# A change to a kernel

A Trainium2 kernel in Tile for eight cores. Each change is traced through the code before it is run; then its result is given, and at the end why.

## The inputs

From the reference program:

~~~python
D_MODEL = 2048
BATCH = 1
SEQ = 1024
DEPTH = 1
MIX_WIDTH = D_MODEL
LRU_WIDTH = MIX_WIDTH // 2
LRU_BLOCKS = 8
LRU_BLOCK_DIM = LRU_WIDTH // LRU_BLOCKS
CONV_WIDTH = 4
LRU_C = 8.0
ATT_WIDTH = MIX_WIDTH - LRU_WIDTH
ATT_HEADS = 8
HEAD_DIM = ATT_WIDTH // ATT_HEADS
KV_LATENT = 256
IDX_HEADS = 16
IDX_DIM = 64
INDEX_TOPK = 256
Q_BLOCK = 128
REL_BUCKETS = 32
REL_MAX_DIST = 128
EPS = 1e-6
IN_SIZES = (
    LRU_WIDTH,
    LRU_WIDTH,
    ATT_HEADS * HEAD_DIM,
    KV_LATENT,
    ATT_WIDTH,
    IDX_HEADS * IDX_DIM,
    IDX_DIM,
    IDX_HEADS,
)
IN_COLS = sum(IN_SIZES)
IN_SPLITS = tuple(int(v) for v in np.cumsum(IN_SIZES)[:-1])
kernel_name = "hymba_rglru_dsa_hybrid"
_drawn_inputs = setup_float32
def setup_float32(seed: int = 0) -> dict:
    key = jax.random.key(0)
    ks = jax.random.split(key, 20)
    f32 = jnp.float32
    nrm = lambda k, shape, scale: jax.random.normal(k, shape, f32) * scale
    a0 = jax.random.uniform(ks[9], (DEPTH, LRU_WIDTH), f32, 0.9, 0.999)
    s0 = a0 ** (1.0 / LRU_C)
    lam = jnp.log(s0) - jnp.log1p(-s0)
    return {
        "x": nrm(ks[0], (BATCH, SEQ, D_MODEL), 1.0),
        "norm_g": 1.0 + nrm(ks[1], (DEPTH, D_MODEL), 0.02),
        "w_in": nrm(ks[2], (DEPTH, D_MODEL, IN_COLS), D_MODEL ** -0.5),
        "conv_w": nrm(ks[3], (DEPTH, CONV_WIDTH, LRU_WIDTH), CONV_WIDTH ** -0.5),
        "conv_b": nrm(ks[4], (DEPTH, LRU_WIDTH), 0.01),
        "lru_wa": nrm(ks[5], (DEPTH, LRU_BLOCKS, LRU_BLOCK_DIM, LRU_BLOCK_DIM), LRU_BLOCK_DIM ** -0.5),
        "lru_ba": nrm(ks[6], (DEPTH, LRU_WIDTH), 0.01),
        "lru_wx": nrm(ks[7], (DEPTH, LRU_BLOCKS, LRU_BLOCK_DIM, LRU_BLOCK_DIM), LRU_BLOCK_DIM ** -0.5),
        "lru_bx": nrm(ks[8], (DEPTH, LRU_WIDTH), 0.01),
        "lru_lambda": lam,
        "ckv_norm_g": 1.0 + nrm(ks[10], (DEPTH, KV_LATENT), 0.02),
        "idx_k_norm_g": 1.0 + nrm(ks[11], (DEPTH, IDX_DIM), 0.02),
        "idx_k_norm_b": nrm(ks[12], (DEPTH, IDX_DIM), 0.01),
        "w_uk": nrm(ks[13], (DEPTH, ATT_HEADS, HEAD_DIM, KV_LATENT), HEAD_DIM ** -0.5),
        "w_uv": nrm(ks[14], (DEPTH, ATT_HEADS, KV_LATENT, HEAD_DIM), KV_LATENT ** -0.5),
        "w_out": nrm(ks[15], (DEPTH, MIX_WIDTH, D_MODEL), MIX_WIDTH ** -0.5),
        "rel_bias": nrm(ks[16], (REL_BUCKETS, ATT_HEADS), 0.5),
        "final_norm_g": 1.0 + nrm(ks[17], (D_MODEL,), 0.02),
    }
def setup_float32(seed=0):
    import zlib
    import numpy as np
    out = dict(_drawn_inputs(seed))
    spreads = {}
    factors = {'norm_g': 4.841,
     'conv_b': 10.77,
     'lru_ba': 64.0,
     'lru_bx': 64.0,
     'ckv_norm_g': 8.0,
     'idx_k_norm_g': 8.0,
     'idx_k_norm_b': 8.0,
     'final_norm_g': 8.002}
    for name, (base, spread) in spreads.items():
        noise = np.random.default_rng([zlib.crc32(name.encode()), seed]).standard_normal(out[name].shape)
        drawn = base * np.exp(spread * noise) if base else spread * noise
        out[name] = __import__('jax').numpy.asarray(drawn.astype(out[name].dtype))
    for name, factor in factors.items():
        out[name] = (out[name] * factor).astype(out[name].dtype)
    return out
def setup_inputs():
    return {k: jnp.asarray(v).astype(jnp.bfloat16) for k, v in setup_float32(0).items()}
~~~

## The kernel

This version passes the check below.

~~~python
import math
from contextlib import ExitStack
import ml_dtypes
import numpy as np
import concourse.bass as bass
from concourse.replica_groups import get_cc_xor_peer_info
from concourse import mybir
F32 = mybir.dt.float32
BF = mybir.dt.bfloat16
H16 = mybir.dt.float16
A = mybir.AluOpType
ACT = mybir.ActivationFunctionType
NEG = -1.0e30
EPS = 1e-6
S, D, K16 = 1024, 2048, 16
TOPK = 256
PLAN = ((1, 1), (2, 0), (2, 0), (2, 1), (1, 1), (2, 1))
NS2 = 4
NS4 = 6
SHARD = ("core_a", "core_b", "hbm")
def input_shard_spec():
    return {
        "conv_w": (None, None, SHARD),
        "conv_b": (None, SHARD),
        "lru_wa": (None, SHARD, None, None),
        "lru_ba": (None, SHARD),
        "lru_wx": (None, SHARD, None, None),
        "lru_bx": (None, SHARD),
        "lru_lambda": (None, SHARD),
    }
def _t5_bucket(dist):
    n = np.maximum(dist, 0)
    nf = np.maximum(n, 1).astype(np.float32)
    large = 16 + (np.log(nf / np.float32(16)) / np.float32(math.log(8.0)) * np.float32(16)).astype(np.int32)
    return np.where(n < 16, n, np.minimum(large, 31))
def _tables():
    bf = ml_dtypes.bfloat16
    i = np.arange(128)
    tbl = np.zeros((15, 128, 128), np.float32)
    for dlt in range(15):
        dd = dlt - 7
        tbl[dlt] = np.where(8 * (127 - i[None, :]) + dd <= 8 * i[:, None], 0.0, NEG)
    m = np.arange(256)
    oh = np.zeros((32, 15, 256), np.float32)
    for dlt in range(15):
        b = _t5_bucket(8 * (m - 127) - (dlt - 7))
        oh[b, dlt, m] = 1.0
    st = np.zeros((8, 128, 16), np.float32)
    for j in range(8):
        n = (8 * i + j + 1).astype(np.float64)
        st[j, :, 0] = 1.0 / n
        st[j, :, 1] = -np.sqrt(np.maximum(TOPK - 1, 0) / np.maximum(n - TOPK + 1, 1)) - 1e-3
        st[j, :, 2] = np.sqrt(np.maximum(n - TOPK, 0) / TOPK) + 1e-3
        st[j, :, 3] = np.where(n <= TOPK, -1.0e29, 0.0)
    st[:, :, 4:7] = (st[:, :, 2:3] - st[:, :, 1:2]) / 3
    st[:, :, 8:11] = np.arange(1, 4)
    st[:, :, 12:16] = 1024.5 - 2 * TOPK
    st[:, :, 12] = 1024.5 - TOPK
    return tbl.astype(bf), oh.reshape(32, 15 * 256).astype(bf), st
def kernel(tc, ins, outs, dbg=None):
    nc = tc.nc
    pid = nc.partition_id()
    G = [list(range(8))]
    x, w_in = ins["x"][0], ins["w_in"][0]
    out = outs[0][0]
    tbl_np, oh_np, st_np = _tables()
    tbl_d = nc.inline_tensor(tbl_np, name="c_tbl")
    oh_d = nc.inline_tensor(oh_np, name="c_oh")
    st_d = nc.inline_tensor(st_np, name="c_st")
    id_d = nc.inline_tensor(np.eye(128, dtype=np.float32), name="c_id")
    fl_d = nc.inline_tensor(np.ascontiguousarray(np.eye(128, dtype=np.float32)[::-1]), name="c_fl")
    v_d = nc.dram_tensor("v_bias", [8, 8, 256], BF)
    def dump(name, ap):
        if dbg is not None and name in dbg:
            nc.sync.dma_start(out=dbg[name][:, :], in_=ap)
    with ExitStack() as es:
        P = es.enter_context(tc.tile_pool(name="sb", bufs=1))
        PS = es.enter_context(tc.psum_pool(name="ps", bufs=1))
        def t(shape, dt, name, tag=None, bufs=1):
            return P.tile(shape, dt, name=name, tag=tag or name, bufs=bufs)
        def big(name):
            return PS.tile([128, 1024], F32, name=name, tag="big", bufs=2)
        def small(name, shape=(128, 512), dt=F32):
            return PS.tile(list(shape), dt, name=name, tag="small", bufs=4)
        V, AC, PO, TE = nc.vector, nc.scalar, nc.gpsimd, nc.tensor
        xT = t([128, K16, S], BF, "xT", tag="bigA")
        wv = w_in.rearrange("(k p) c -> p k c", p=128)
        x_own = t([128, D], BF, "x_own")
        idf = t([128, 128], F32, "idf")
        flf = t([128, 128], F32, "flf")
        flh = t([128, 128], H16, "flh")
        flb = t([128, 128], BF, "flb")
        g16 = t([16, 128], BF, "g16")
        rows8 = t([8, 128], BF, "rows8")
        cb = t([128, 8, 128], BF, "cb")
        st = t([128, 16], F32, "st")
        oh = t([32, 2048], BF, "oh", tag="acc")
        relb = t([32, 8], BF, "relb")
        gck = t([128, 256], BF, "gck")
        gik = t([128, 2, 64], BF, "gik")
        bik = t([128, 2, 64], BF, "bik")
        wax = t([128, 2, 128], BF, "wax")
        w_uk = t([128, 8, 256], BF, "w_uk")
        w_uv = t([128, 8, 2, 128], BF, "w_uv")
        k_src = t([128, 256], BF, "k_src")
        k_all = t([128, 8, 256], BF, "k_all")
        rr_src = t([128, 128], F32, "rr_src")
        rr_il = t([128, 8, 128], F32, "rr_all")
        qi_src = t([128, 8, 2, 128], BF, "qi_src", tag="qix", bufs=2)
        qi_all = t([128, 8, 2, 128], BF, "qi_all", tag="qix", bufs=2)
        c_src = t([128, 512], H16, "c_src")
        c_all = t([128, 8, 512], H16, "c_all")
        q_src = t([128, 8, 128], H16, "q_src", tag="s2", bufs=NS2)
        q_all = t([128, 8, 128], H16, "q_all")
        gb_src = t([128, 8, 128], H16, "gb_src", tag="s2", bufs=NS2)
        gb_all = t([128, 8, 128], H16, "gb_all")
        ya_src = t([128, 8, 128], H16, "ya_src", tag="s2", bufs=NS2)
        ya_all = t([128, 8, 128], H16, "ya_all")
        idh = t([128, 128], H16, "idh")
        idb = t([128, 128], BF, "idb")
        ones = t([128, 128], F32, "ones")
        nhalf = t([128, 2], F32, "nhalf")
        phalf = t([128, 1], F32, "phalf")
        gT = t([128, 16], F32, "gT")
        lru_s = t([128, 8], F32, "lru_s")
        hba = t([128, 2], F32, "hba")
        sp4 = t([128, 1], F32, "sp4")
        nsp4 = t([128, 1], F32, "nsp4")
        Wlo = t([128, K16, 208], BF, "Wlo", tag="Wlo")
        junk = t([128, D], BF, "junk", tag="o4")
        wA = [t([128, 4, 464], BF, f"wA{c}", tag="s4w", bufs=16) for c in range(4)]
        W16 = [t([128, 4, 464], H16, f"W16_{c}", tag="s4w", bufs=16) for c in range(4)]
        wB = [t([128, K16, 128], BF, f"wB{n}", tag="s4w", bufs=16) for n in range(4)]
        xg = xT[:].bitcast(H16)
        SY = nc.sync
        E = mybir.EngineType
        with tc.manual_schedule(engines={E.PE, E.DVE, E.Activation, E.Pool, E.SP}):
            PO.dma_start(out=g16[:], in_=ins["norm_g"][0].rearrange("(k p) -> k p", p=128))
            PO.dma_start(out=idf[:], in_=id_d[:, :])
            PO.dma_start(out=flf[:], in_=fl_d[:, :])
            PO.dma_start(out=rows8[0:4, :], in_=ins["conv_w"][0])
            PO.dma_start(out=rows8[4:5, :], in_=ins["conv_b"][:, :])
            PO.dma_start(out=rows8[5:6, :], in_=ins["lru_ba"][:, :])
            PO.dma_start(out=rows8[6:7, :], in_=ins["lru_bx"][:, :])
            PO.dma_start(out=rows8[7:8, :], in_=ins["lru_lambda"][:, :])
            def load_xT(k):
                SY.dma_start_transpose(out=xT[:, k, :], in_=x[:, k * 128:(k + 1) * 128])
            for c in range(4):
                ks = slice(4 * c, 4 * c + 4)
                SY.dma_start(out=wA[c][:, :, 0:128], in_=wv[:, ks, bass.ds(pid * 128 + 4352, 128)])
                load_xT(4 * c)
                SY.dma_start(out=wA[c][:, :, 128:208], in_=wv[:, ks, 5376:5456])
                SY.dma_start(out=wA[c][:, :, 208:464], in_=wv[:, ks, 3072:3328])
                for k in range(4 * c + 1, 4 * c + 4):
                    if k == 14:
                        SY.dma_start(out=x_own[:], in_=x.rearrange("(i j) d -> i j d", j=8)[:, bass.ds(pid, 1), :].rearrange("i j d -> i (j d)"))
                    load_xT(k)
            SY.dma_start(out=gck[:], in_=ins["ckv_norm_g"][0].partition_broadcast(128))
            for a in range(2):
                SY.dma_start(out=gik[:, a, :], in_=ins["idx_k_norm_g"][0].partition_broadcast(128))
                SY.dma_start(out=bik[:, a, :], in_=ins["idx_k_norm_b"][0].partition_broadcast(128))
            PO.dma_start(out=st[:], in_=st_d[bass.ds(pid, 1), :, :].rearrange("j q c -> q (j c)"))
            PO.dma_start(out=relb[:], in_=ins["rel_bias"][:, :])
            wcol = lambda n: wv[:, :, bass.ds(pid * 128 + (2048, 0, 1024, 3328)[n], 128)]
            for k in range(0, K16, 8):
                SY.dma_start(out=wB[1][:, k:k + 8, :], in_=wcol(1)[:, k:k + 8, :])
            SY.dma_start(out=cb[:], in_=tbl_d[bass.ds(7 - pid, 8), :, :].rearrange("r q i -> q r i"))
            SY.dma_start(out=oh[:], in_=oh_d[:, bass.ds((7 - pid) * 256, 2048)])
            SY.dma_start(out=wB[2][:], in_=wcol(2))
            V.memset(ones[:], 1.0)
            V.memset(nhalf[:], -0.5)
            V.memset(phalf[:], 0.5)
            V.tensor_copy(idb[:], idf[:])
            pg = small("pg", (128, 16), BF)
            TE.transpose(pg[:], g16[:], idb[0:16, 0:16])
            V.tensor_copy(gT[:], pg[:])
            V.tensor_copy(idh[:], idf[:])
            V.tensor_copy(flh[:], flf[:])
            V.tensor_copy(flb[:], flf[:])
            p_qi = big("p_qi")
            p_sh = small("p_sh")
            def scale_x(k):
                V.tensor_scalar(xg[:, k, :], xT[:, k, :], gT[:, k:k + 1], None, A.mult)
            for k in range(K16):
                w = wA[k // 4]
                wk, w16, wl = w[:, k % 4, :], W16[k // 4][:, k % 4, :], Wlo[:, k, :]
                V.tensor_scalar(w16, wk, gT[:, k:k + 1], None, A.mult)
                V.scalar_tensor_tensor(wl, wk[:, 0:208], gT[:, k:k + 1], w16[:, 0:208], A.mult, A.subtract)
                if k >= 3:
                    scale_x(k - 3)
                if k == 6:
                    pr8 = small("pr8", (128, 8), BF)
                    TE.transpose(pr8[:], rows8[:], idb[0:8, 0:8])
                    V.tensor_copy(lru_s[:], pr8[:])
                    V.tensor_scalar(hba[:], lru_s[:, 5:7], 0.5, None, A.mult)
                    AC.activation(sp4[:], lru_s[:, 7:8], ACT.Softplus, scale=-1.0)
                    V.tensor_scalar(sp4[:], sp4[:], 4.0, None, A.mult)
                    V.tensor_scalar(nsp4[:], sp4[:], -1.0, None, A.mult)
                own = xT[:, k, bass.ds(pid, 128, step=8)]
                TE.matmul(p_sh[:, 0:336], lhsT=own, rhs=w16[:, 128:464], start=(k == 0), stop=False)
                TE.matmul(p_sh[:, 0:80], lhsT=own, rhs=wl[:, 128:208], start=False, stop=(k == K16 - 1))
                for h in range(2):
                    ts = slice(512 * h, 512 * h + 512)
                    TE.matmul(p_qi[:, ts], lhsT=w16[:, 0:128], rhs=xT[:, k, ts], start=(k == 0), stop=False)
                for h in range(2):
                    ts = slice(512 * h, 512 * h + 512)
                    TE.matmul(p_qi[:, ts], lhsT=wl[:, 0:128], rhs=xT[:, k, ts], start=False, stop=(k == K16 - 1))
            recv = (k_all, qi_all, c_all, q_all, gb_all, ya_all, rr_il)
            for d in recv:
                PO.tensor_copy(d[:].rearrange("p r f -> p (r f)")[:, 0:16] if len(d.shape) == 3 else d[:, 0, 0, 0:16], xT[:, :, 0])
            cc_cm = tc.collective(replica_groups=G, shared_outs=[d[:] for d in recv], sems=7)
            cc = cc_cm.__enter__()
            def proj_part(n, ps, k0, k1):
                for k in range(k0, k1):
                    for h in range(2):
                        TE.matmul(ps[:, 512 * h:512 * h + 512], lhsT=wB[n][:, k, :], rhs=xg[:, k, 512 * h:512 * h + 512],
                                  start=(k == 0), stop=(k == K16 - 1))
            ssx = t([128, 2], F32, "ssx")
            emsx = t([128, 1], F32, "emsx")
            pw = t([128, 2], F32, "pw")
            dg = t([128, 128], F32, "dg")
            bst = t([128, 6], F32, "bst")
            bag = t([128, 2], F32, "bag")
            kr = t([128, 2], F32, "kr")
            kn = t([128, 2, 64], F32, "kn")
            knb = t([128, 2, 128], BF, "knb")
            cst = t([128, 2], F32, "cst")
            V.scalar_tensor_tensor(junk[:, 1024:2048], x_own[:, 1024:2048], 1.0, x_own[:, 1024:2048], A.mult, A.mult, accum_out=ssx[:, 1:2])
            AC.activation(junk[:, 0:1024], x_own[:, 0:1024], ACT.Square, accum_out=ssx[:, 0:1])
            qiv = [p_qi[:, 512 * h:512 * h + 512].rearrange("p (i s) -> p s i", s=8) for h in range(2)]
            AC.copy(qi_src[:, :, 0, 0:64], qiv[0])
            AC.copy(qi_src[:, :, 0, 64:128], qiv[1])
            V.tensor_scalar(ssx[:, 0:1], ssx[:, 0:1], ssx[:, 1:2], 1.0 / D, A.add, A.mult)
            V.tensor_scalar(emsx[:], ssx[:, 0:1], EPS, EPS, A.add, A.mult)
            V.bn_stats(bst[:], p_sh[:, 0:64])
            V.bn_aggr(bag[:], bst[:])
            V.tensor_scalar(kr[:, 0:1], bag[:, 1:2], emsx[:], None, A.add)
            PO.tensor_tensor(kr[:, 1:2], kr[:, 0:1], nhalf[:, 0:1], A.pow)
            V.tensor_scalar(pw[:, 0:1], ssx[:, 0:1], EPS, None, A.add)
            V.tensor_tensor(qi_src[:, :, 1, 0:64], qiv[0], qi_src[:, :, 0, 0:64], A.subtract)
            p_xa = big("p_xa")
            proj_part(1, p_xa, 0, 4)
            for a in range(2):
                V.tensor_scalar(kn[:, a, :], p_sh[:, 0:64], bag[:, 0:1], kr[:, 1:2], A.subtract, A.mult)
            AC.activation(junk[:, 0:256], p_sh[:, 80:336], ACT.Square, accum_out=cst[:, 0:1])
            V.tensor_tensor(kn[:], kn[:], gik[:], A.mult)
            V.tensor_tensor(kn[:], kn[:], bik[:], A.add)
            knf = kn[:].rearrange("p a b -> p (a b)")
            V.tensor_copy(knb[:, 0, :], knf)
            V.tensor_tensor(knb[:, 1, :], knf, knb[:, 0, :], A.subtract)
            p_kT = small("p_kT", (128, 256))
            for a in range(2):
                TE.matmul(p_kT[:, 128 * a:128 * a + 128], lhsT=knb[:, a, :], rhs=flb[:], start=True, stop=True)
            V.tensor_tensor(qi_src[:, :, 1, 64:128], qiv[1], qi_src[:, :, 0, 64:128], A.subtract)
            V.tensor_copy(k_src[:], p_kT[:])
            inc = cc.remote_dma_broadcast_einops(k_all[:], k_src[:], remote_sem=cc.sems[0], repeat="R p f -> S p R f")
            cc.wait_inc(cc.sems[0], inc, acquire=[k_all[:]])
            inc = cc.remote_dma_broadcast_einops(
                qi_all[:].rearrange("p r a b -> p r (a b)"), qi_src[:].rearrange("p r a b -> p r (a b)"),
                remote_sem=cc.sems[1], rearrange="R p S f -> S p R f")
            cc.wait_inc(cc.sems[1], inc, acquire=[qi_all[:]])
            V.tensor_scalar(pw[:, 1:2], cst[:, 0:1], 1.0 / 256, emsx[:], A.mult, A.add)
            PO.tensor_tensor(pw[:], pw[:], nhalf[:], A.pow)
            for k in range(13, 16):
                scale_x(k)
            V.tensor_scalar(dg[:], idf[:], pw[:, 0:1], None, A.mult)
            p_rr = small("p_rr", (128, 128))
            proj_part(1, p_xa, 4, 13)
            TE.matmul(p_rr[:], lhsT=ones[:], rhs=dg[:], start=True, stop=True)
            V.tensor_copy(rr_src[:], p_rr[:])
            inc = cc.remote_dma_broadcast_einops(rr_il[:], rr_src[:], remote_sem=cc.sems[6], repeat="R p f -> S p R f")
            cc.wait_inc(cc.sems[6], inc, acquire=[rr_il[:]])
            cn = junk[:, 1024:1280].bitcast(H16)
            V.scalar_tensor_tensor(cn, p_sh[:, 80:336], pw[:, 1:2], gck[:], A.mult, A.mult)
            vb = t([8, 2048], BF, "vb", tag="Wlo")
            for n in range(4):
                pv = small(f"pv{n}", (8, 512))
                TE.matmul(pv[:], lhsT=relb[:], rhs=oh[:, 512 * n:512 * n + 512], start=True, stop=True)
                AC.copy(vb[:, 512 * n:512 * n + 512], pv[:])
            proj_part(1, p_xa, 13, K16)
            wab = t([128, 16], F32, "wab")
            wsg = t([128, 16], F32, "wsg")
            AC.activation(wab[:], p_sh[:, 64:80], ACT.Abs)
            AC.activation(wsg[:], p_sh[:, 64:80], ACT.Sign)
            p_cT = small("p_cT", (128, 4, 128))
            TE.matmul(p_cT[:, 0:2, :], lhsT=flh[:], rhs=cn, start=True, stop=True)
            for ct in range(2):
                TE.matmul(p_cT[:, 2 + ct, :], lhsT=cn[:, ct * 128:ct * 128 + 128], rhs=flh[:], start=True, stop=True)
            V.tensor_copy(c_src[:], p_cT[:].rearrange("p a b -> p (a b)"))
            inc = cc.remote_dma_broadcast_einops(c_all[:], c_src[:], remote_sem=cc.sems[2], repeat="R p f -> S p R f")
            cc.wait_inc(cc.sems[2], inc, acquire=[c_all[:]])
            gates = [wB[0][:, 0, 0:1], wB[3][:, 0, 0:1], w_uk[:, 0, 0:1], wax[:, 0, 0:1], w_uv[:, 0, 0, 0:1]]
            for g in gates:
                PO.tensor_copy(g, qi_all[:, 7, 0, 0:1])
            SY.dma_start(out=w_uk[:], in_=ins["w_uk"][0].rearrange("h d c -> d h c"))
            SY.dma_start(out=wax[:, 0, :], in_=ins["lru_wa"][0, 0])
            SY.dma_start(out=wax[:, 1, :], in_=ins["lru_wx"][0, 0])
            SY.dma_start(out=wB[0][:], in_=wcol(0))
            SY.dma_start(out=wB[3][:], in_=wcol(3))
            SY.dma_start(out=w_uv[:], in_=ins["w_uv"][0].rearrange("h (t c) d -> c h t d", c=128))
            SY.dma_start(out=v_d[:, :, :].rearrange("h a m -> h (a m)"), in_=vb[:])
            LW = lambda name: t([128, 1024], F32, name, tag="s4w", bufs=16)
            ctmp, xc, av, om = LW("ctmp"), LW("xc"), LW("av"), LW("om")
            th = [LW("th0"), LW("th1")]
            bh = [t([128, 2, 8, 128], BF, f"bh{h}", tag="s4w", bufs=16) for h in range(4)]
            for h in range(8):
                bhd = SY.dma_start(out=bh[h // 2][:, h % 2, :, :], in_=bass.AP(v_d, h * 2048, [[1, 128], [256, 8], [1, 128]]))
            xa = t([128, 1027], F32, "xa", tag="xa")
            V.memset(xa[:, 0:3], 0.0)
            V.tensor_tensor(xa[:, 3:1027].rearrange("p (i r) -> p r i", r=8), p_xa[:].rearrange("p (i r) -> p r i", r=8), rr_il[:], A.mult)
        NR = 8
        acc = t([128, 1024], F32, "acc", tag="acc")
        xch = t([128, 1024], H16, "xch", tag="s2", bufs=NS2)
        LR = lambda name: t([128, 1024], F32, name, tag="s4", bufs=NS4)
        gfin = t([128, D], BF, "gfin", tag="Wlo")
        w_out, last = [], [bhd, bhd]
        def load_w_out(n):
            for k in range(len(w_out), len(w_out) + n):
                w = t([128, D], BF, f"wo{k}", tag="s4w", bufs=16)
                d = SY.dma_start(out=w[:], in_=ins["w_out"][0][128 * k:128 * k + 128, :])
                if len(last) >= 2:
                    tc.add_manual_dep(d.ins, last[-2].ins.name, mybir.DependencyInfo(mybir.DependencyClass.Sync, mybir.DependencyReason.DATA), reason="two loads in flight")
                last.append(d)
                w_out.append(w)
        L2 = lambda name: t([128, 1024], H16, name, tag="s2", bufs=NS2)
        flat = lambda a: a[:].rearrange("p a b -> p (a b)")
        p_ga = big("p_ga")
        ga, tha, gb, thb = L2("ga"), L2("tha"), L2("gb"), L2("thb")
        with tc.manual_schedule(engines={E.PE, E.DVE, E.Activation, E.Pool, E.SP}):
            def gate(n, h):
                pgt = small(f"p_gate{n}{h}")
                TE.matmul(pgt[:], lhsT=wax[:, n, :], rhs=xch[:, 512 * h:512 * h + 512], start=True, stop=True)
                AC.activation(th[n][:, 512 * h:512 * h + 512], pgt[:], ACT.Tanh, bias=hba[:, n:n + 1], scale=0.5)
            io8 = t([128, 8], F32, "io8")
            for n in range(8):
                PO.memset(io8[:, n:n + 1], float(n + 1))
            PO.tensor_scalar(ctmp[:], xa[:, 0:1024], lru_s[:, 0:1], lru_s[:, 4:5], A.mult, A.add)
            V.tensor_scalar(xc[:], xa[:, 1:1025], lru_s[:, 1:2], None, A.mult)
            for n in range(2, 4):
                V.scalar_tensor_tensor(xc[:], xa[:, n:n + 1024], lru_s[:, n:n + 1], xc[:], A.mult, A.add)
            PO.tensor_tensor(xc[:], xc[:], ctmp[:], A.add)
            def f_gates():
                for n in range(2):
                    gate(n, 0)
                    gate(n, 1)
                PO.tensor_scalar(th[1][:], th[1][:], 1.0, 1.0, A.add, A.mult)
                PO.tensor_tensor(th[1][:], th[1][:], xc[:], A.mult)
            def f_av():
                AC.activation(av[:], th[0][:], ACT.Exp, bias=nsp4[:], scale=nsp4[:])
                PO.tensor_tensor(om[:], av[:], av[:], A.mult)
            def f_decay():
                AC.activation(th[0][:], th[0][:], ACT.Tanh, bias=sp4[:], scale=sp4[:])
                PO.tensor_scalar(om[:], om[:], 1.0, 1.0, A.add, A.mult)
                PO.tensor_tensor(om[:], om[:], th[0][:], A.mult)
            fill = {
                2: lambda: V.tensor_copy(xch[:], xc[:]),
                3: f_gates,
                4: f_av,
                5: f_decay,
            }
            gsteps = [round(16 * n / 13) for n in range(14)]
            for s in range(8):
                R2 = [LR(f"R{2 * s + e}") for e in range(2)]
                for half in range(2):
                    rs = slice(4 * half, 4 * half + 4)
                    cs = slice(512 * half, 512 * half + 512)
                    pab = [small(f"sc{s}_{half}_{e}") for e in range(2)]
                    for n, (a, b) in enumerate(((0, 0), (1, 0), (0, 1))):
                        for e in range(2):
                            pr = slice(64 * e, 64 * e + 64)
                            TE.matmul(pab[e][:], lhsT=qi_all[pr, s, a, :], rhs=k_all[pr, rs, 128 * b:128 * b + 128],
                                      start=(n == 0), stop=(n == 2))
                    for e in range(2):
                        AC.activation(R2[e][:, cs], pab[e][:], ACT.Relu, scale=wab[:, 2 * s + e:2 * s + e + 1])
                    if 0 < 2 * s + half < 14:
                        proj_part(2, p_ga, gsteps[2 * s + half - 1], gsteps[2 * s + half])
                if s in fill:
                    fill[s]()
                for e in range(2):
                    hh = 2 * s + e
                    prev = flat(cb) if hh == 0 else acc[:]
                    V.scalar_tensor_tensor(acc[:], R2[e][:], wsg[:, hh:hh + 1], prev, A.mult, A.add)
                    if hh == 0:
                        cm = t([128, 1024], BF, "cm", tag="s2", bufs=NS2)
                        V.tensor_scalar(cm[:], flat(cb), -1.0, None, A.is_ge)
                    if hh == 12:
                        V.tensor_tensor(ga[:].rearrange("p (i r) -> p r i", r=8), p_ga[:].rearrange("p (i r) -> p r i", r=8), rr_il[:], A.mult)
            AC.activation(tha[:], ga[:], ACT.Tanh, scale=0.5)
            AC.activation(om[:], om[:], ACT.Sqrt)
            PO.tensor_scalar(tha[:], tha[:], 1.0, 0.25, A.add, A.mult)
            ksum = t([128, 2], F32, "ksum")
            M = LR("M")
            V.scalar_tensor_tensor(M[:], acc[:], 1.0, cm[:], A.mult, A.mult, accum_out=ksum[:, 0:1])
            V.scalar_tensor_tensor(M[:], M[:], 1.0, M[:], A.mult, A.mult, accum_out=ksum[:, 1:2])
            sc = t([128, 36], F32, "sc")
            mu, mm, sg, lo, hi, hib, wr, c1, nn = (sc[:, n:n + 1] for n in range(9))
            T4, c4, ind4, w0, w1, base = (sc[:, n:n + 3] for n in range(12, 36, 4))
            PO.tensor_scalar(mu, ksum[:, 0:1], st[:, 0:1], 1.0, A.mult, A.mult)
            PO.tensor_scalar(mm, mu, mu, 1 - 1e-4, A.mult, A.mult)
            PO.tensor_scalar(wr, mu, -1.0, mu, A.mult, A.max)
            PO.tensor_scalar(mu, wr, -2e-3, mu, A.mult, A.add)
            PO.tensor_scalar(wr, wr, 4e-3 / 3, 1.0, A.mult, A.mult)
            V.scalar_tensor_tensor(sg, ksum[:, 1:2], st[:, 0:1], mm, A.mult, A.subtract)
            PO.tensor_tensor(sg, sg, phalf[:], A.pow)
            V.scalar_tensor_tensor(lo, sg, st[:, 1:2], mu, A.mult, A.add)
            V.tensor_scalar(w0, st[:, 4:7], sg, wr, A.mult, A.add)
            V.tensor_scalar(T4[:, 0:2], st[:, 8:10], w0[:, 0:1], lo, A.mult, A.add)
            Sl = LR("Sl")
            PO.memset(om[:, 0:1], 1.0)
            PO.tensor_tensor(th[1][:], th[1][:], om[:], A.mult)
            PO.tensor_tensor(tha[:], tha[:], ga[:], A.mult)
            qabs = t([128, 8, 2, 128], H16, "qabs")
            PQ = {}
            def mm_qabs(n):
                pq = PQ[n] = small(f"pq{n}", (128, 4, 128))
                for e in range(2):
                    for ct in range(2):
                        TE.matmul(pq[:, 2 * e + ct, :], lhsT=w_uk[:, 2 * n + e, ct * 128:ct * 128 + 128], rhs=q_all[:, 2 * n + e, :], start=True, stop=True)
            def cp_qabs(n):
                AC.activation(qabs[:, 2 * n:2 * n + 2, :, :].rearrange("p h a b -> p (h a b)"), PQ[n][:].rearrange("p a b -> p (a b)"), ACT.Copy, scale=128 ** -0.5)
            def out_mm(half, src, c4):
                po = small(f"pout{half}{c4}")
                for k in range(8):
                    TE.matmul(po[:], lhsT=src[:, k, :], rhs=w_out[8 * half + k][:, 512 * c4:512 * c4 + 512], start=(k == 0), stop=(k == 7))
                return po
            def xres(c4):
                return xres2[c4 // 2][:, 512 * (c4 % 2):512 * (c4 % 2) + 512]
            def out_ya(c4):
                AC.copy(xres(c4), pouts[c4][:])
                add_x(c4)
            def add_x(c4):
                PO.tensor_tensor(xres(c4), xres(c4), x_own[:, 512 * c4:512 * c4 + 512], A.add)
            p_q = big("p_q")
            proj_part(0, p_q, 0, K16)
            p_gb = big("p_gb")
            proj_part(3, p_gb, 0, K16)
            def rec(n):
                if n == 2:
                    V.tensor_tensor_scan(th[1][:], av[:], th[1][:], 0.0, A.mult, A.add)
                elif n == 3:
                    V.tensor_tensor(ya_src[:].rearrange("p s i -> p i s"), tha[:].rearrange("p (i s) -> p i s", s=8),
                                    th[1][:].rearrange("p (i s) -> p i s", s=8), A.mult)
                    inc = cc.remote_dma_broadcast_einops(ya_all[:], ya_src[:], remote_sem=cc.sems[5], rearrange="R p S f -> S p R f")
                    cc.wait_inc(cc.sems[5], inc, acquire=[ya_all[:]])
                elif n == 1:
                    V.tensor_tensor(q_src[:], p_q[:].rearrange("p (i r) -> p r i", r=8), rr_il[:], A.mult)
                    inc = cc.remote_dma_broadcast_einops(q_all[:], q_src[:], remote_sem=cc.sems[3], rearrange="R p S f -> S p R f")
                    cc.wait_inc(cc.sems[3], inc, acquire=[q_all[:]])
                    V.tensor_scalar(Sl[:], acc[:], lo, None, A.subtract)
                elif n == 5:
                    V.tensor_tensor(gb[:].rearrange("p (r i) -> p r i", r=8), p_gb[:].rearrange("p (i r) -> p r i", r=8), rr_il[:], A.mult)
            load_w_out(K16)
            SY.dma_start(out=gfin[:], in_=ins["final_norm_g"][:].partition_broadcast(128))
            xres2 = [LR(f"xres{n}") for n in range(2)]
            PL = {}
            def e_bias(h):
                pl = PL[h] = big(f"pl{h}")
                for half in range(2):
                    TE.matmul(pl[:, 512 * half:512 * half + 512], lhsT=idb[:], rhs=bh[0][:, h, 4 * half:4 * half + 4, :], start=True, stop=False)
            def e_pl(h):
                pl = PL[h] if h < 2 else big(f"pl{h}")
                PL[h] = pl
                for half in range(2):
                    for ct in range(2):
                        TE.matmul(pl[:, 512 * half:512 * half + 512], lhsT=qabs[:, h, ct, :],
                                  rhs=c_all[:, 4 * half:4 * half + 4, 256 + 128 * ct:384 + 128 * ct], start=(ct == 0 and h > 1), stop=(ct == 1))
            for rd, (na, nv) in enumerate(PLAN):
                for n in range(na):
                    AC.activation(junk[:, 1024 * n:1024 * n + 1024], acc[:], ACT.Sign, bias=T4[:, n + 1:n + 2], scale=-1.0, accum_out=c4[:, n + 1:n + 2])
                if nv:
                    V.tensor_scalar(cm[:], acc[:], T4[:, 0:1], 0.0, A.is_lt, A.add, accum_out=c4[:, 0:1])
                if rd:
                    V.tensor_scalar(lo, nn, w1[:, 0:1], lo, A.mult, A.add)
                last_rd = rd == len(PLAN) - 1
                if last_rd:
                    V.tensor_tensor(hib, lo, w0[:, 0:1], A.add)
                else:
                    na1, nv1 = PLAN[rd + 1]
                    m = na1 + nv1
                    V.tensor_scalar(w1, w0, 1.0 / (1 + m), None, A.mult)
                    V.tensor_scalar(base[:, 0:m], st[:, 8:8 + m], w1[:, 0:1], lo, A.mult, A.add)
                rec(rd)
                V.scalar_tensor_tensor(ind4[:, 1 - nv:1 + na], c4[:, 1 - nv:1 + na], 0.0, st[:, 13 - nv:13 + na], A.add, A.is_le, accum_out=nn)
                if last_rd:
                    V.tensor_scalar(hi, nn, w0[:, 0:1], hib, A.mult, A.add)
                else:
                    V.scalar_tensor_tensor(T4[:, 1 - nv1:1 + na1], w0[:, 0:m], nn, base[:, 0:m], A.mult, A.add)
                    w0, w1 = w1, w0
                if rd == 3:
                    pouts = [out_mm(0, ya_all, c4) for c4 in range(2)]
                if rd == 2:
                    e_bias(0)
                    mm_qabs(0)
                    cp_qabs(0)
                    e_pl(0)
                if rd == 5:
                    out_ya(0)
                    e_bias(1)
                    e_pl(1)
                    mm_qabs(1)
                    pouts.append(out_mm(0, ya_all, 2))
            AC.activation(junk[:, 0:1024], acc[:], ACT.Sign, bias=hi, scale=-1.0, accum_out=c1)
            PO.tensor_scalar(c1, c1, 0.5, float(TOPK - 512), A.mult, A.add)
            PO.tensor_scalar(c1, c1, 1.0, 8.0, A.max, A.min)
            AC.activation(thb[:], gb[:], ACT.Tanh, scale=0.5)
            PO.tensor_scalar(thb[:], thb[:], 1.0, 1.0, A.add, A.mult)
            PO.tensor_tensor(flat(gb_src), thb[:], gb[:], A.mult)
            AC.copy(xres(1), pouts[1][:])
            cp_qabs(1)
            mm_qabs(2)
            inc = cc.remote_dma_broadcast_einops(gb_all[:], gb_src[:], remote_sem=cc.sems[4], rearrange="R p S f -> S p R f")
            cc.wait_inc(cc.sems[4], inc, acquire=[gb_all[:]])
            V.scalar_tensor_tensor(M[:], acc[:], hi, Sl[:], A.is_lt, A.mult)
            m8 = t([128, 8], F32, "m8")
            V.max(m8[:], M[:])
            V.tensor_scalar(m8[:], m8[:], 0.0, st[:, 3:4], A.max, A.add)
            oneh = t([128, 8], F32, "oneh")
            th_ = t([128, 1], F32, "theta")
            V.scalar_tensor_tensor(oneh[:], io8[:], c1, m8[:], A.is_equal, A.mult, accum_out=th_[:])
            mb = t([128, 1024], BF, "mb")
            V.tensor_scalar(mb[:], Sl[:], th_[:], NEG, A.is_lt, A.mult)
            dump("acc", acc[:]); dump("mb", mb[:])
            LMs = t([128, 2, 1024], F32, "LMs", tag="bigA")
            yb = t([128, 8, 128], H16, "yb", tag="q_all")
            PR, Z, DZ, PP, PT, OT, MX, PY = {}, {}, {}, {}, {}, {}, {}, {}
            def bm(h):
                return bh[h // 2][:, h % 2, :, :].rearrange("p r i -> p (r i)")
            def e_bm(h, eng):
                eng.tensor_tensor(bm(h), bm(h), mb[:], A.add)
            def e_ttr(h):
                MX[h] = t([128, 1], F32, f"mx{h}", tag="mx", bufs=4)
                V.tensor_tensor_reduce(LMs[:, h % 2, :], PL[h][:], bm(h) if h > 1 else mb[:], -1.0, 3.0e38, A.add, A.min, MX[h][:])
            def e_exp(h):
                PR[h] = t([128, 8, 128], H16, f"pr{h}", tag="s2", bufs=NS2)
                Z[h] = t([128, 1], F32, f"z{h}", tag="z", bufs=4)
                AC.activation(flat(PR[h]), LMs[:, h % 2, :], ACT.Exp, bias=MX[h][:], scale=-1.0, accum_out=Z[h][:])
            def e_norm(h):
                DZ[h] = t([128, 128], H16, f"dz{h}", tag="dz", bufs=2)
                V.reciprocal(Z[h][:], Z[h][:])
                V.tensor_scalar(DZ[h][:], idh[:], Z[h][:], None, A.mult)
            def e_pp(h):
                PT[h] = t([128, 8, 128], H16, f"pT{h}", tag="qix", bufs=2)
                for half in range(2):
                    pp = small(f"pp{h}{half}")
                    for r in range(4):
                        TE.matmul(pp[:, 128 * r:128 * r + 128], lhsT=PR[h][:, 4 * half + r, :], rhs=DZ[h][:], start=True, stop=True)
                    PP[h, half] = pp
            def e_pT(h, copy, half):
                copy(PT[h][:, 4 * half:4 * half + 4, :].rearrange("p a b -> p (a b)"), PP[h, half][:])
            def e_po(h):
                po = small(f"po{h}", (128, 2, 128))
                for ct in range(2):
                    for r in range(8):
                        TE.matmul(po[:, ct, :], lhsT=c_all[:, r, ct * 128:ct * 128 + 128], rhs=PT[h][:, r, :], start=(r == 0), stop=(r == 7))
                OT[h] = t([128, 2, 128], H16, f"oT{h}", tag="oT", bufs=2)
                AC.copy(OT[h][:], po[:])
            def e_py(h):
                if h < 7:
                    PY[0] = small(f"py{h}", (128, 2, 128))
                py = PY[0][:, h // 7, :]
                for ct in range(2):
                    TE.matmul(py, lhsT=w_uv[:, h, ct, :], rhs=OT[h][:, ct, :], start=(ct == 0), stop=(ct == 1))
                V.scalar_tensor_tensor(yb[:, h, :], py, 0.5, gb_all[:, h, :], A.mult, A.mult)
            e_ttr(0)
            e_exp(0)
            AC.copy(xres(2), pouts[2][:])
            cp_qabs(2)
            e_pl(2)
            mm_qabs(3)
            e_ttr(1)
            e_bm(2, V)
            for h in range(3, 8):
                e_bm(h, PO)
            for c4 in range(1, 3):
                add_x(c4)
            e_norm(0)
            for i in range(8):
                if 0 < i < 6:
                    e_pl(i + 2)
                e_pp(i)
                if i + 1 < 8:
                    e_exp(i + 1)
                if i + 2 < 8:
                    e_ttr(i + 2)
                e_pT(i, AC.copy, 0)
                e_pT(i, V.tensor_copy, 1)
                if i + 1 < 8:
                    e_norm(i + 1)
                if i == 0:
                    cp_qabs(3)
                if i > 0:
                    e_po(i - 1)
                if i == 7:
                    p_out = {n: big(f"p_out{n}") for n in (2, 3)}
                    for k in range(8):
                        TE.matmul(p_out[3][:, 0:512], lhsT=ya_all[:, k, :], rhs=w_out[k][:, 1536:2048], start=(k == 0), stop=False)
                if i > 1:
                    e_py(i - 2)
            p_out.update({n: small(f"p_out{n}") for n in range(2)})
            def out_yb(c4, k):
                TE.matmul(p_out[c4][:, 0:512], lhsT=yb[:, k, :],
                          rhs=w_out[8 + k][:, 512 * c4:512 * c4 + 512], start=(k == 0 and c4 < 3), stop=(k == 7))
            for c4 in range(4):
                out_yb(c4, 0)
            e_po(7)
            e_py(6)
            for k in range(1, 6):
                for c4 in range(4):
                    out_yb(c4, k)
                if k == 3:
                    e_py(7)
            dump("ya", flat(ya_all)); dump("yb", flat(yb))
            fs = t([128, 4], F32, "fs")
            fr = t([128, 1], F32, "fr")
            o_src = t([128, 4, 512], BF, "o_src", tag="acc")
            def times_g(c4, eng):
                xr = xres2[c4 // 2][:, 512 * (c4 % 2):512 * (c4 % 2) + 512]
                eng.tensor_tensor(xr, xr, gfin[:, 512 * c4:512 * c4 + 512], A.mult)
            for c4 in range(4):
                for k in range(6, 8):
                    out_yb(c4, k)
                V.tensor_tensor(xres(c4), p_out[c4][:, 0:512], xres(c4) if c4 < 3 else x_own[:, 1536:2048], A.add)
                AC.activation(junk[:, 512 * c4:512 * c4 + 512], xres2[c4 // 2][:, 512 * (c4 % 2):512 * (c4 % 2) + 512], ACT.Square, accum_out=fs[:, c4:c4 + 1])
                if c4 < 2:
                    times_g(c4, PO)
            times_g(2, V)
            V.tensor_reduce(fr[:], fs[:], mybir.AxisListType.X, A.add)
            V.tensor_scalar(fr[:], fr[:], 1.0 / D, EPS, A.mult, A.add)
            times_g(3, V)
            PO.tensor_tensor(fr[:], fr[:], nhalf[:, 0:1], A.pow)
            cc_cm.__exit__(None, None, None)
            o_big = t([128, 4, 8, 512], BF, "o_big", tag="bigA")
            ov = out.rearrange("(i r) c -> i r c", r=8)
            with tc.collective(replica_groups=G, shared_outs=[o_big[:]], sems=4) as oc:
                for c4 in range(4):
                    if c4 % 2:
                        AC.activation(o_src[:, c4, :], xres(c4), ACT.Copy, scale=fr[:])
                    else:
                        V.tensor_scalar(o_src[:, c4, :], xres(c4), fr[:], None, A.mult)
                for arm in tc.SwitchCoreId([E.Pool, E.SP, E.Activation], n=128):
                    rank = arm.logical % 8
                    if rank:
                        peer = get_cc_xor_peer_info(arm.logical, rank, node_id_4=arm.node_id_4)
                        for c4 in range(4):
                            oc.remote_dma(o_big[:, c4, rank, :], o_src[:, c4, :], remote_sem=oc.sems[c4], pid=peer.peer_pid,
                                          routing_id=peer.peer_routing_id, dma_engine_mask=peer.peer_dma_mask)
                        continue
                    oc.wait_entry_barrier(synchronizes=[])
                    n = sum(bin(get_cc_xor_peer_info(arm.logical ^ r, r, node_id_4=arm.node_id_4).peer_dma_mask).count("1") for r in range(1, 8))
                    for c4 in range(4):
                        oc.wait_inc(oc.sems[c4], n, acquire=[o_big[:, c4]])
                    for c4 in range(4):
                        cs = slice(512 * c4, 512 * c4 + 512)
                        AC.dma_start(out=ov[:, 0, cs], in_=o_src[:, c4, :])
                        SY.dma_start(out=ov[:, 1:8, cs], in_=o_big[:, c4, 1:8, :])
~~~

## The check

Each version is built for the chip and then run in the instruction-level simulator with its race detector on. The run must end, and the outputs must be finite and agree with the reference within bounds. A version can fail by a data race, a semaphore race, a deadlock, NaN or inf, wrong values, a read of memory that it has not written, or a refusal by the build. The simulator fills memory that was never written with NaN and refuses most reads of bytes that still belong to an earlier tile. Tile gives a tile its slot at its first write; tiles of one tag take their slots in the order in which the code first writes them, while other ready work may be reordered; a deadlock over slots is found when the kernel is built.

## Change 1, to the kernel above

~~~diff
--- before.py
+++ after.py
@@ -14,6 +14,7 @@
 EPS = 1e-6
 S, D, K16 = 1024, 2048, 16
 TOPK = 256
+WARM = 15
 PLAN = ((1, 1), (2, 0), (2, 0), (2, 1), (1, 1), (2, 1))
 NS2 = 4
 NS4 = 6
@@ -493,6 +494,9 @@
                     mm_qabs(0)
                     cp_qabs(0)
                     e_pl(0)
+                    warm = small("warm")
+                    for n in range(WARM):
+                        TE.matmul(warm[:], lhsT=idb[:], rhs=bh[0][:, 1, 0:4, :], start=True, stop=True)
                 if rd == 5:
                     out_ya(0)
                     e_bias(1)
@@ -563,10 +567,7 @@
                 V.scalar_tensor_tensor(yb[:, h, :], py, 0.5, gb_all[:, h, :], A.mult, A.mult)
             e_ttr(0)
             e_exp(0)
-            AC.copy(xres(2), pouts[2][:])
-            cp_qabs(2)
             e_pl(2)
-            mm_qabs(3)
             e_ttr(1)
             e_bm(2, V)
             for h in range(3, 8):
@@ -580,13 +581,19 @@
                 e_pp(i)
                 if i + 1 < 8:
                     e_exp(i + 1)
-                if i + 2 < 8:
+                if i == 0:
+                    cp_qabs(2)
+                    AC.copy(xres(2), pouts[2][:])
+                if i + 2 < 8 and i != 5:
                     e_ttr(i + 2)
                 e_pT(i, AC.copy, 0)
                 e_pT(i, V.tensor_copy, 1)
                 if i + 1 < 8:
                     e_norm(i + 1)
-                if i == 0:
+                if i == 5:
+                    e_ttr(i + 2)
+                if i == 1:
+                    mm_qabs(3)
                     cp_qabs(3)
                 if i > 0:
                     e_po(i - 1)
~~~

### Trace

1. The diff, hunk by hunk.
 - Hunk 1 adds the constant `WARM = 15`.
 - Hunk 2, in round `rd == 2`: a new PSUM tile `warm` of tag "small" (4 slots, one bank each). It gets 15 matmuls with `idb` and `bh[0][:, 1, 0:4, :]`.
 - Hunk 3, before the head loop: `AC.copy(xres(2), pouts[2][:])`, `cp_qabs(2)` and `mm_qabs(3)` are removed.
 - Hunk 4, inside the loop: `cp_qabs(2)` and the copy into `xres(2)` now run at i = 0 after `e_exp(1)`. `e_ttr(7)` at i = 5 moves after `e_pT` and `e_norm(6)`. `mm_qabs(3)` and `cp_qabs(3)` run at i = 1. Tags touched include "small", "big", "s4" (through `xres2`), and "q_all" (through `q_all`/`yb`).

2. Operands of `warm`. `idb` is BF [128,128], written by `V.tensor_copy(idb[:], idf[:])`. The moving operand is BF with 4 × 128 = 512 columns, and the output is 512 fp32, one 2 KiB bank, as the Trainium skill's PSUM page requires of one matmul. `bh[0]` was filled by the two DMAs for h = 0 and h = 1, and slice 1 is the one `e_bias(1)` also reads. `e_bm` starts at h = 2, so nothing modifies it. Every matmul has `start=True`, so no old sum matters, and nobody reads `warm`. Legal operands, with written inputs.

3. Does `warm` exhaust the "small" slots? At rd 2 the previous small tile is `pq0`, whose reader `cp_qabs(0)` comes earlier in the code. The gate and score tiles are read long before. At rd 3 `pouts[0]` and `pouts[1]` take slots; `warm` has no accessor after its 15th matmul, so its release depends on PE work alone. At rd 5 `out_ya(0)` reads `pouts[0]`, then `pq1` and `pouts[2]` are written. Live there: `pouts[1]`, `pq1`, `pouts[2]`, three of four. After the rounds, `AC.copy(xres(1), pouts[1][:])` and `cp_qabs(1)` precede `mm_qabs(2)`, leaving `pouts[2]` and `pq2` live. No cycle appears.

4. Slots in the changed head loop. Before i = 0 `pouts[2]` and `pq2` are still live, because their readers moved. `e_pp(0)` writes `pp00` and `pp01`: four live, four slots, exactly full. The next small writes are at i = 1, `pp10` and `pp11`. By then `cp_qabs(2)`, the copy of `pouts[2]` and both `e_pT(0)` have come. At i = 1 after `e_pT(1)`, `pq3` is written and read, then `po0`. A middle trip, i = 4, has `pp40`, `pp41`, `po3`, `py2`, each read in the same trip. At i = 7 `pp70`, `pp71`, `po6`, `py5` behave the same. No slot waits on a later instruction.

5. Are `qabs` heads ready? `e_pl(h)` reads `qabs[:, h]`, and `cp_qabs(n)` writes heads 2n and 2n+1. `e_pl(2)` and `e_pl(3)` (i = 1) need n = 1, done after the rounds. `e_pl(4)` at i = 2 and `e_pl(5)` at i = 3 need n = 2, now at i = 0. `e_pl(6)` at i = 4 and `e_pl(7)` at i = 5 need n = 3, now at i = 1. Every write precedes its read.

6. `yb` shares tag "q_all" with `q_all`, one slot. Could the delayed `mm_qabs(3)` meet the reused slot? `mm_qabs(3)` is the last reader of `q_all`, at i = 1; `yb` is first written by `e_py(0)` at i = 2. The first write of `yb` still follows.

7. `e_ttr(7)` at i = 5. `PL[7]` comes from `e_pl(7)` at the head of that trip. Its big slot was `pl5`'s, read by `e_ttr(5)` at i = 3. `LMs[:, 1, :]` was last read by `e_exp(5)` at i = 4. `e_exp(7)` reads the result at i = 6. On Vector the order becomes `e_pT(5)`, `e_norm(6)`, `e_ttr(7)`, with no input from a later trip.

8. Who writes `xres(2)` before its first read? `xres(2)` is `xres2[1][:, 0:512]`, the first half of tile `xres1` of tag "s4". Between hunks 3 and 4 stand unchanged lines: `for c4 in range(1, 3): add_x(c4)`, ahead of `e_norm(0)` and `for i in range(8)`. `add_x(2)` is `PO.tensor_tensor(xres(2), xres(2), x_own[:, 1024:1536], A.add)`. In the old code the removed `AC.copy(xres(2), pouts[2][:])` stood earlier and supplied those bytes. The copy is now in the loop at i = 0, after `add_x(2)` in code order.

9. Is there another earlier writer of `xres1`? `out_ya(0)` writes `xres2[0][:, 0:512]`, and `AC.copy(xres(1), ...)` writes `xres2[0][:, 512:1024]`. `xres(3)` is the second half of `xres1`, first written at the final sum. No line writes any byte of `xres1` before `add_x(2)`. So the add is the tile's first access, reading its own unwritten input. Tag "s4" has 6 slots and has served R0 to R15, `M`, `Sl` and `xres0`, so the bytes are an earlier tile's.

10. Can issue order put the copy first? The dependency follows code order: the later ACT copy overwrites what the GpSimd add wrote, so it is held behind the add, not ahead of it. Even if the read were tolerated, the copy would then erase the added `x_own`, and `V.tensor_tensor(xres(c4), p_out[c4][:, 0:512], xres(c4) ...)` would give columns 1024 to 1535 without the residual. That second fault comes later than the read.

11. Weighing. The warm-up matmuls, slot counts, `qabs` order and `yb` reuse all close. One fault is certain on every schedule: `add_x(2)` reads half of `xres1` before its only supplier. The forecast is a refused read of bytes that belong to an earlier tile; wrong values from the lost residual rank second, as they would show only at the output.

Verdict before the run: it reads memory that it has not written, or goes out of bounds (chance of passing: 3 in 100).

### Result

The version read memory that it had not written, or went out of bounds.

~~~text
concourse.bass_interp.WorkerFailure: Worker process crashed during simulation: 1 (exit code 1), 2 (exit code 1), 3 (exit code 1), 4 (exit code 1), 5 (exit code 1), 6 (exit code 1), 7 (exit code 1), 8 (exit code 1)
Worker 1 raised RuntimeError: Attempt to read data for sbuf tensor xres1_919 (id: 133) accessed memory that's potentially conflicting with
- R13_744 (line 81, id: 108)
(The other workers' errors are in this exception's `raised`, and on stderr.)
~~~

## Trying a fix

Steps 8 and 9 found this fault. The refused tile `xres1` is `xres2[1]`, read by `add_x(2)`; `R13` held the "s4" slot six tiles before it. A repair must place `add_x(2)` behind the moved `AC.copy(xres(2), pouts[2][:])`, keeping the later copy.

~~~diff
--- before.py
+++ after.py
@@ -573,6 +573,5 @@
             for h in range(3, 8):
                 e_bm(h, PO)
-            for c4 in range(1, 3):
-                add_x(c4)
+            add_x(1)
             e_norm(0)
             for i in range(8):
@@ -585,4 +584,5 @@
                     cp_qabs(2)
                     AC.copy(xres(2), pouts[2][:])
+                    add_x(2)
                 if i + 2 < 8 and i != 5:
                     e_ttr(i + 2)
~~~

The copy becomes the first write of `xres1`, and the add then reads written bytes and keeps the residual. Only Pool work that already stood behind the `e_bm` calls moves; no tile is added. The hidden risk is tag "small": `pouts[2]`, `pq2`, `pp00` and `pp01` fill four slots, but both older readers precede `pp10`. Head 7's delayed `e_ttr` still precedes `e_exp(7)`. A pass is expected. Chance of passing: 94 in 100.

The patched version passed the check.

The pass confirms that the read of `xres1` was the fault and that nothing else in change 1, beyond the order of this add and this copy, fails the check in the simulator; the patched version was not run on a chip. The patch cures it: `add_x(2)` now follows the copy that fills its bytes. It keeps all of change 1 and gives up only the early place of that one add. `add_x(1)` stays before the loop, since `xres(1)` is copied there.

## Why change 1 failed

The deciding rule comes from the check's statement: a tile gets its slot at its first write, and most reads of bytes that still belong to an earlier tile are refused. In the passing kernel the copy `AC.copy(xres(2), pouts[2][:])` stood before the adds and was that first write.

A chip would likely be harmed too (not run): the later copy overwrites the sum, so columns 1024 to 1535 lose the `x_own` residual.

The trace in hindsight. Step 8 decided it, by asking who writes `xres(2)` before `add_x(2)`, and step 9 confirmed that no other line does; both hold. The result bears out step 9's claim that the bytes are an earlier tile's. Step 10's second fault, the copy erasing the added residual, was never reached by the failing run; the patched version does not have it, since `add_x(2)` follows the copy. The failing version was built, and the build finds a deadlock over slots, so it bears out the slot claims of steps 3 and 4. That run then stopped at this read and gave no verdict on the parts of change 1 that run after it. The patched version keeps those parts of change 1 and passed, which supports them in the simulator only. No step rested on a left-out line.

To carry over. When a copy that first fills a tile is moved later, check every line between its old and new place for a read or a write of the bytes that the copy fills, such as an add that reads its own output. A read there finds unwritten bytes, and a write there is overwritten by the copy.
